# A change to a kernel

A Trainium2 kernel in Tile. Each change is traced through the code before it is run; then its result is given, and at the end why.

## The inputs

From the reference program:

~~~python
D_MODEL = 1024
BATCH = 1
SEQ = 512
DEPTH = 2
DEC_BATCH = 8
DEC_SEQ = 8
PAST_LEN = 4096
PAGE_SIZE = 128
N_EVEN = (DEPTH + 1) // 2
N_ODD = DEPTH // 2
MIX_HALF = D_MODEL // 2
A_WIDTH = MIX_HALF
CONV_W = 3
B_KDIM = 128
B_VDIM = 128
B_HEADS = MIX_HALF // B_VDIM
C_KDIM = 128
C_VDIM = 128
C_HEADS = MIX_HALF // C_VDIM
D_HDIM = 64
D_HEADS = MIX_HALF // D_HDIM
D_WIDTH = D_HEADS * D_HDIM
D_W_RANK = 64
D_A_RANK = 64
D_G_RANK = 128
D_FF = ((8 * D_MODEL // 3 + 127) // 128) * 128
N_MEM = 256
X_HEADS = 4
X_HDIM = D_MODEL // X_HEADS
CHUNK = 64
NORM_EPS = 1e-6
RWKV_GN_EPS = 64e-5
ROPE_BASE = 10000.0
EVEN_SIZES = (A_WIDTH, A_WIDTH, A_WIDTH, B_HEADS * B_KDIM, B_HEADS * B_KDIM, B_HEADS * B_VDIM, B_HEADS * B_VDIM)
C_SIZES = (C_HEADS * C_KDIM, C_HEADS * C_KDIM, C_HEADS * C_VDIM, C_HEADS * C_VDIM)
D_SIZES = (D_WIDTH, D_WIDTH, D_WIDTH, D_W_RANK, D_A_RANK, D_G_RANK)
EVEN_IN = sum(EVEN_SIZES)
C_IN = sum(C_SIZES)
D_IN = sum(D_SIZES)
ODD_IN = C_IN + D_IN
~~~

The reference program's inputs, by name, type and shape:

~~~text
x_prompt: float32 [1, 512, 1024]
x_sample: float32 [8, 8, 1024]
state_conv: float32 [1, 8, 2, 512]
state_hgrn: float32 [1, 8, 4, 128, 128]
state_ret: float32 [1, 8, 4, 128, 128]
state_rwkv: float32 [1, 8, 8, 64, 64]
state_shift: float32 [1, 8, 1792]
cache_mem_k: float32 [2, 8, 256, 4, 256]
cache_mem_v: float32 [2, 8, 256, 4, 256]
mem_prompt: float32 [1, 256, 1024]
ffn1_norm: float32 [2, 1024]
ffn1_w_gu: float32 [2, 1024, 5632]
ffn1_w_down: float32 [2, 2816, 1024]
mix_norm: float32 [2, 1024]
even_w_in: float32 [1, 1024, 3584]
even_w_out: float32 [1, 1024, 1024]
conv_w: float32 [1, 3, 512]
hgrn_lb: float32 [2, 512]
hgrn_gnorm: float32 [1, 512]
odd_w_in: float32 [1, 1024, 3840]
odd_w_out: float32 [1, 1024, 1024]
ret_gnorm: float32 [1, 512]
rwkv_mu: float32 [1, 1792]
rwkv_w0: float32 [1, 512]
rwkv_w2: float32 [1, 64, 512]
rwkv_a0: float32 [1, 512]
rwkv_a2: float32 [1, 64, 512]
rwkv_g2: float32 [1, 128, 512]
rwkv_k_k: float32 [1, 512]
rwkv_k_a: float32 [1, 512]
rwkv_r_k: float32 [1, 8, 64]
rwkv_lnx_g: float32 [1, 512]
rwkv_lnx_b: float32 [1, 512]
xattn_norm: float32 [2, 1024]
mem_norm: float32 [2, 1024]
xattn_wq: float32 [2, 1024, 1024]
xattn_wkv: float32 [2, 1024, 2048]
xattn_wo: float32 [2, 1024, 1024]
ffn2_norm: float32 [2, 1024]
ffn2_w_gu: float32 [2, 1024, 5632]
ffn2_w_down: float32 [2, 2816, 1024]
final_norm: float32 [1024]
~~~

## The kernel

This version passes the check below. Parts that the changes do not touch are left out, as marked.

~~~python
import math
from contextlib import ExitStack
import ml_dtypes
import numpy as np
import concourse.bass as bass
import concourse.tile as tile
from concourse import mybir
F32 = mybir.dt.float32
F32R = mybir.dt.float32r
U8 = mybir.dt.uint8
BF16 = mybir.dt.bfloat16
AF = mybir.ActivationFunctionType
# ... lines 13 to 20 left out
T = TP + NB * TS
# ... lines 22 to 30 left out
IN_SHAPES = {
# ... lines 32 to 37 left out
    'odd_w_in': (1, 1024, 3840), 'odd_w_out': (1, 1024, 1024), 'ret_gnorm': (1, 512), 'rwkv_mu': (1, 1792),
# ... lines 39 to 122 left out
class Net:
    def __init__(self, ctx, tc, a, o):
# ... lines 125 to 127 left out
        self.wp = sb("weights", 2)
        self.kp = sb("chunks", 1)
        self.sp = sb("small", 4)
        self.dp = ctx.enter_context(tc.tile_pool(name="dram", bufs=1, space=bass.MemoryType.DRAM))
        self.pd = ctx.enter_context(tc.tile_pool(name="pd", bufs=2, space=bass.MemoryType.PSUM))
        self.pm = ctx.enter_context(tc.tile_pool(name="pm", bufs=4, space=bass.MemoryType.PSUM))
        self.bufs = dict(m=7, g0=6, g1=6, t0=3, t1=3)
        self.n = 0
        self.tmp = 't'
        self.lane = 0
# ... lines 138 to 140 left out
    def ct(self, tag, dt=F32):
        if tag in ('g', 't'):
            tag += str(self.lane)
        return self.kp.tile([P, T], dt, tag=tag, bufs=self.bufs[tag], name=self.nm(tag))
    def ct2(self, lane, dt=F32):
        return self.kp.tile([P, 2, T], dt, tag=f"x{lane}", bufs=4, name=self.nm("x"))
    def pair(self, dt=F32):
        return self.kp.tile([P, 2, T], dt, tag="y", bufs=6, name=self.nm("y"))
    def two(self, paired, dt=F32R):
        if not paired:
            return self.ct('m', dt), self.ct('m', dt)
        t = self.pair(dt)
        return t[:, 0], t[:, 1]
    def tt(self):
        return self.ct(self.tmp)
    def small(self, w, dt=F32, tag=None, bufs=4):
        if tag == 'S0':
            return self.sp.tile([P, w], dt, tag=tag, bufs=bufs, name=self.nm("S0"))
        return self.sp.tile([P, w], dt, tag=f"{tag or 's'}_{w}_{self.lane}", bufs=bufs, name=self.nm("s"))
    def psd(self):
        return self.pd.tile([P, 2, 512], F32, tag="d", name=self.nm("pd"))
    def psm(self, lane=None):
        lane = self.lane if lane is None else lane
        return self.pm.tile([P, 512], F32, tag=f"m{lane}", bufs=2, name=self.nm("pm"))
    @staticmethod
    def v2(ap):
        return ap.rearrange("p (a n) -> p a n", a=2)
# ... lines 168 to 188 left out
    def setup_rest(self):
        nc, a = self.nc, self.a
        vecs = [self.load_vecs('a', ['mix_norm', 'xattn_norm', 'mem_norm', 'ffn2_norm', 'final_norm', 'conv_w', 'hgrn_lb',
                                     'hgrn_gnorm', 'ret_gnorm'], nc.sync),
# ... lines 193 to 195 left out
        def rest():
            for turn in vecs:
                turn()
            lv = self.ct('m').bitcast(BF16)[:, :8 * P]
# ... lines 200 to 208 left out
    def raw(self):
        return self.wp.tile([P, 2048], F32, tag="raw", bufs=2, name=self.nm("raw"))
# ... lines 211 to 227 left out
    def load_vecs(self, tag, names, queue):
        nc, a = self.nc, self.a
        raw = self.ct('m')[:, :P]
        vec = self.cp.tile([P, 16 if tag == 'n' else P], F32, tag=f"vc{tag}", name=f"vec{tag}")
        r = 0
        for n in names:
# ... lines 234 to 238 left out
            queue.dma_start(raw[r:r + k], ap)
            self.vo[n] = (vec, r)
            r += k
        def turn():
            ps = self.psd()[:, 0]
            nc.tensor.transpose(ps[:, :r], raw[:r], self.ident[:r, :r])
            nc.scalar.copy(vec[:, :r], ps[:, :r])
        return turn
    def vec(self, name, i, n=1):
        t, o = self.vo[name]
        return t[:, o + i:o + i + n]
    def unit(self, *srcs, ksplit=False):
# ... lines 251 to 253 left out
        raw = self.raw()[:, :nk * cols].rearrange("p (k f) -> p k f", k=nk)
        c = 0
        for s in srcs:
            nc.sync.dma_start(raw[:, :, c:c + s.shape[1]], s.rearrange("(k p) f -> p k f", p=P))
            c += s.shape[1]
        out = []
        if ksplit:
            for k in range(0, nk, nk // 2):
                h = self.wp.tile([P, nk // 2, cols], F32R, tag="wh", bufs=3, name=self.nm("wh"))
                l = self.wp.tile([P, nk // 2, cols], F32R, tag="wl", bufs=3, name=self.nm("wl"))
                nc.scalar.copy(h, raw[:, k:k + nk // 2])
                nc.vector.tensor_sub(l, raw[:, k:k + nk // 2], h.bitcast(F32))
                out.append((h, l))
            return out
        step = 1024 // nk // P * P
        for c in range(0, cols, step):
            n = nk * step
            h = self.wp.tile([P, 1024], F32R, tag="wh", bufs=3, name=self.nm("wh"))
            l = self.wp.tile([P, 1024], F32R, tag="wl", bufs=3, name=self.nm("wl"))
            h, l = (t[:, :n].rearrange("p (k f) -> p k f", k=nk) for t in (h, l))
            nc.scalar.copy(h, raw[:, :, c:c + step])
            nc.vector.tensor_sub(l, raw[:, :, c:c + step], h.bitcast(F32))
            out += [(h[:, :, m:m + P], l[:, :, m:m + P]) for m in range(0, step, P)]
        return out
    def mm3(self, w, xin):
        nc = self.nc
        wh, wl = w
        ps = self.psd()
        nk = len(xin)
        for k, (xh, xl) in enumerate(xin):
            for w, xs in ((wh, (xh, xl)), (wl, (xh,))):
                for xi, x in enumerate(xs):
                    for hf in range(2):
                        nc.tensor.matmul(
                            ps[:, hf, :TH], w[:, k], x[:, hf * TH:(hf + 1) * TH],
                            start=(k == 0 and w is wh and xi == 0), stop=(k == nk - 1 and w is wl))
        return ps[:, :, :TH]
    def product(self, ps, w, x, more=False):
        (wh, wl), (xh, xl) = w, x
# ... lines 293 to 301 left out
    def form_hi(self, xf, f, j, src, g=None):
# ... lines 303 to 305 left out
        else:
            self.nc.scalar.activation(h, src, AF.Identity, scale=g)
# ... lines 308 to 313 left out
    def token_blocks(self, c, name, base):
# ... lines 315 to 317 left out
        g, x = self.vec(name, base + c), self.xT[:, c]
# ... lines 319 to 321 left out
    def token_sums(self, xf):
        nc, (name, base) = self.nc, self.xg
        x = [[self.xT[:, c, hs] for hs in (slice(0, TH), slice(TH, T))] for c in range(KD)]
        g = [self.vec(name, base + c) for c in range(KD)]
        d, four = {}, range(4)
        def first():
            xf.update({f: self.token_tiles(f, False) for f in ('T1', 'T2', 'T4')})
            d['t'] = [self.v2(self.ct('g1')) for _ in four]
            for j in four:
                nc.vector.tensor_sub(d['t'][j][:, 0], x[2 * j][1], x[2 * j][0])
                nc.scalar.activation(d['t'][j][:, 0], d['t'][j][:, 0], AF.Identity, scale=g[2 * j])
# ... lines 333 to 363 left out
    def split(self, x, tag='y'):
# ... lines 365 to 367 left out
        else:
            h, l = self.ct(tag, F32R), self.ct(tag, F32R)
# ... lines 370 to 372 left out
    def norm_chunk(self, c, name, base, squares=True):
        nc = self.nc
        x = self.xT[:, c]
        g = self.vec(name, base + c)
        if c == 0:
            self.xn = []
            self.acc = self.kp.tile([P, T], F32, tag="acc", bufs=1, name=self.nm("acc"))
        if name[:3] == 'ffn':
            self.token_blocks(c, name, base)
        elif name != 'final_norm':
            t = self.ct2(c % 2, F32R)
            h, l = t[:, 0], t[:, 1]
            nc.scalar.activation(h, x, AF.Identity, scale=g)
            nc.vector.scalar_tensor_tensor(l, x, g, h.bitcast(F32), ALU.mult, ALU.subtract)
            self.xn.append((h, l))
        else:
# ... lines 389 to 391 left out
            nc.scalar.activation(h, x, AF.Identity, scale=g)
            self.xn.append(h)
        if squares:
            self.square(c, nc.vector if name == 'final_norm' and c == KD - 1 else nc.gpsimd)
    def square(self, c, eng):
        nc, x = self.nc, self.xT[:, c]
        sq = self.tt() if c else self.acc
# ... lines 399 to 404 left out
        ps = self.psm()
        for i, t0 in enumerate(self.TOK):
            self.nc.tensor.matmul(ps[:, i * g:(i + 1) * g], sq[:, t0:t0 + P], rhs)
        return ps[:, :5 * g]
    def inv_rms(self, sq, rhs, scale, eps):
        ps = self.column_sums(sq, rhs)
        rs = self.small(ps.shape[1])
        self.rsqrt(rs, ps, scale, eps)
        return rs
    def rsqrt(self, rs, x, scale, eps):
# ... lines 415 to 417 left out
        if scale is None:
            nc.vector.tensor_scalar(ms, x, 1e-24, None, ALU.max)
            nc.scalar.activation(st, ms, AF.Sqrt)
        else:
            nc.scalar.activation(st, x, AF.Sqrt, scale=scale, bias=eps)
            nc.vector.tensor_scalar(ms, x, scale, eps, ALU.mult, ALU.add)
# ... lines 424 to 426 left out
        nc.vector.tensor_scalar(t, t, -0.5, 1.5, ALU.mult, ALU.add)
        nc.vector.tensor_mul(rs, rs, t)
    def inv_rms_all(self, sq, lhsT, scale, eps, out, t, paired=False):
        nc = self.nc
        ps = [self.psm(1 if paired else None), self.psm(1 if paired else None)]
# ... lines 432 to 434 left out
        for hf, hs in enumerate(half):
            nc.scalar.activation(t[:, hs], ps[hf][:, :TH], AF.Ln, scale=scale, bias=self.eps[:, int(eps != EPS):][:, :1])
        nc.scalar.activation(out, t, AF.Exp, scale=-0.5)
        nc.vector.scalar_tensor_tensor(t, out, -0.5 * scale, out, ALU.mult, ALU.mult)
        for hf, hs in enumerate(half):
            nc.vector.scalar_tensor_tensor(t[:, hs], ps[hf][:, :TH], eps / scale, t[:, hs], ALU.add, ALU.mult)
        nc.vector.scalar_tensor_tensor(out, t, 1.5, out, ALU.add, ALU.mult)
        return out
    def norm_finish(self, paired=False):
        self.rstd = self.kp.tile([P, T], F32, tag="rstd", bufs=1, name=self.nm("rstd"))
        self.inv_rms_all(self.acc, self.cst('one').to_broadcast([P, P]), 1.0 / D, EPS, self.rstd, self.tt(),
                         paired)
    def ffn(self, l, which, nxt, begin=None, then=None):
# ... lines 448 to 451 left out
        def loads():
            rest.append(then())
# ... lines 454 to 457 left out
        def gate_up(m0, hid, downs):
            z = []
            half = lambda n, t: self.v2(z[n])[:, t]
            rs = lambda t: self.v2(self.rstd)[:, t]
            def gate(n, t, a, b, s):
                if not z:
                    z.extend(self.ct('g') for _ in range(2))
                if t is None:
                    nc.vector.tensor_mul(self.v2(z[n]), a, self.v2(self.rstd))
# ... lines 467 to 471 left out
            def gated(n=None):
                for t in z if n is None else z[n:n + 1]:
                    nc.scalar.activation(t, t, AF.Silu)
                for t in z if n is None else z[n:n + 1]:
                    nc.gpsimd.tensor_mul(t, t, self.rstd)
            def up(n, t, a, b, s):
                if t is None:
                    nc.vector.tensor_mul(self.v2(z[n]), a, self.v2(z[n]))
# ... lines 480 to 484 left out
            def done():
                for t in z:
                    hid.append(self.split(t, next(tags)))
            wg, wu = gu[:, m0 * P:(m0 + 2) * P], gu[:, (KF + m0) * P:(KF + m0 + 2) * P]
            if m0 == 0:
                ts = [lambda n=n: steps[n]() for n in range(8)]
                st.plain(wg, x, gate, [[ts[0]], [ts[1]], [], [ts[2], lambda: gated(0)]], {2: finish, 3: loads} if then else {1: finish}, False)
                st.plain(wu, x, up, [[], [lambda: gated(1), ts[3]], [ts[4]], [ts[5]]], {}, True)
                st.waiting += [(9, ts[6]), (10, done), (11, ts[7])]
                return
            st.seven(wg, x, gate, gated, 3, 10, downs[0], {})
            st.seven(wu, x, up, done, 5, 9, downs[1], {6: lambda: rest.pop()()} if then and m0 == 2 else {})
        def down(c0, c1, hid, last):
            def add(m, ps):
                self.add_x(m, ps, 0.5)
                return (lambda: nxt(m)) if last else None
            return [st.full(dn[c0 * P:c1 * P, m * P:(m + 1) * P], hid, c1 - c0, m, add) for m in range(KD)]
        parts = [(0, 2), (2, 6), (6, 10), (10, 14), (14, 18), (18, 22)]
        left = []
        for c0, c1 in parts:
            hid = []
            at = [{5: 1}, {1: 1, 4: 1}, {1: 1, 4: 1}, {0: 1, 2: 1, 4: 1}] if left else [{}, {}]
            at = [{k: [left.pop(0) for _ in range(n)] for k, n in d.items()} for d in at]
            for m0 in range(c0, c1, 2):
                gate_up(m0, hid, at[m0 - c0:m0 - c0 + 2])
            left = down(c0, c1, hid, c1 == KF)
        st.tail(left, 2)
        st.prime()
        if begin:
            begin()
        x.update(self.xf)
        steps.extend(self.token_sums(x))
        st.emit()
    def col_scale(self, ps):
        t = self.tt()
        self.nc.vector.tensor_mul(self.v2(t), ps, self.v2(self.rstd))
        return t
    def half_tanh(self, ps):
        nc = self.nc
        z, t = self.tt(), self.tt()
        nc.vector.tensor_mul(self.v2(z), ps, self.v2(self.rstd_h))
        nc.scalar.activation(t, z, AF.Tanh)
        return z, t
    def silu_of(self, ps):
        z, t = self.half_tanh(ps)
        out = self.ct('m')
        self.nc.vector.scalar_tensor_tensor(out, t, 1.0, z, ALU.add, ALU.mult)
        return out
    def half_rstd(self):
        self.rstd_h = self.kp.tile([P, T], F32, tag="acc", bufs=1, name=self.nm("rh"))
        self.nc.scalar.mul(self.rstd_h, self.rstd, 0.5)
    def token_major(self, x, tag, scale=None, sample=True):
        nc = self.nc
        ps = self.psm()
        if not isinstance(x, list):
            x = [x[:, c * P:min(T, (c + 1) * P)] for c in range(5)]
        for c in range(4):
            if isinstance(x[c], tuple):
                for r, half in enumerate(x[c]):
                    nc.tensor.matmul(ps[r * 64:(r + 1) * 64, c * P:(c + 1) * P], half, self.ident)
            else:
                nc.tensor.transpose(ps[:, c * P:(c + 1) * P], x[c], self.ident)
        v = self.ct(tag)
        if scale is None:
            nc.scalar.copy(v[:, :TP], ps)
        else:
            nc.scalar.activation(v[:, :TP], ps, AF.Identity, scale=scale[0])
        return (v, self.token_major_s(x[4], scale)) if sample else v
    def token_major_s(self, x, scale=None):
        nc = self.nc
        ps = self.psm()
        nc.tensor.transpose(ps[:64, :P], x, self.ident)
        v = self.small(P, tag="tok", bufs=3)
        if scale is None:
            nc.scalar.copy(v[:64], ps[:64, :P])
        else:
            nc.scalar.activation(v[:64], ps[:64, :P], AF.Identity, scale=scale[1])
        return v
    def linear_heads(self, h, att, atts, qh, ktok, kstok, vtok, vstok, dec, dec_s, s_in, s_out, p_out):
        nc = self.nc
        o = self.ct('g')
        S = None
        for c in range(4):
            cs = slice(c * P, (c + 1) * P)
            ps = self.psm()
            nc.tensor.matmul(ps[:, :P], vtok[:, cs], att[:, cs], start=True, stop=(c == 0))
            if c:
                nc.tensor.matmul(ps[:, :P], S, qh[:, cs], start=False, stop=True)
            nc.scalar.copy(o[:, cs], ps[:, :P])
            pu = self.psm()
            nc.tensor.matmul(pu[:, :P], ktok[:, cs], vtok[:, cs])
            Sn = self.small(P, tag="S", bufs=2)
            if c == 0:
                nc.vector.tensor_copy(Sn, pu[:, :P])
            else:
                nc.vector.scalar_tensor_tensor(Sn, S, dec(c), pu[:, :P], ALU.mult, ALU.add)
            S = Sn
        nc.sync.dma_start(p_out, S)
        s0 = []
        for hf in range(2):
            s0.append(self.small(512, tag="S0", bufs=2).rearrange("p (b v) -> p b v", b=4))
            nc.sync.dma_start(s0[hf], s_in[hf * 4:(hf + 1) * 4].rearrange("b k v -> k b v"))
        ps = self.psm()
        nc.tensor.matmul(ps[:, :64], vstok[:64], atts[:64])
        pi = self.psm()
        for b in range(NB):
            nc.tensor.matmul(pi[:, b * TS:(b + 1) * TS], s0[b // 4][:, b % 4], qh[:, TP + b * TS:TP + (b + 1) * TS])
        nc.scalar.copy(o[:, TP:], ps[:, :64])
        nc.vector.tensor_add(o[:, TP:], o[:, TP:], pi[:, :64])
        shp = [64, 4, P]
        for hf in range(2):
            bs = slice(hf * 4, (hf + 1) * 4)
            vm = self.ct('g')[:64, :512].rearrange("p (b v) -> p b v", b=4)
            nc.gpsimd.tensor_mul(vm, vstok[:64].unsqueeze(1).to_broadcast(shp),
                                 self.cst('bm')[:64, bs].unsqueeze(2).to_broadcast(shp))
            pu = self.psm()
            nc.tensor.matmul(pu, kstok[:64], vm.rearrange("p b v -> p (b v)"))
            if isinstance(dec_s, float):
                nc.gpsimd.tensor_scalar(s0[hf], s0[hf], dec_s, None, ALU.mult)
            else:
                nc.gpsimd.tensor_mul(s0[hf], s0[hf], dec_s[:, bs].unsqueeze(2).to_broadcast([P, 4, P]))
            sv = s0[hf].rearrange("p b v -> p (b v)")
            nc.vector.tensor_add(sv, sv, pu)
            nc.sync.dma_start(s_out[bs].rearrange("b k v -> k b v"), s0[hf])
        return o
    def head_norm(self, o, gn, sg):
        nc = self.nc
        sq = self.ct('g')
        nc.scalar.activation(sq, o, AF.Square)
        rs = self.inv_rms_all(sq, self.cst('one').to_broadcast([P, P]), 1.0 / P, EPS, self.ct('g'), self.tt())
        nc.vector.scalar_tensor_tensor(o, o, gn, rs, ALU.mult, ALU.mult)
        nc.vector.tensor_mul(sg, o, sg)
        return sg
    def gla(self, h, q, f, k, vt):
        nc, a, o_ = self.nc, self.a, self.o
        vtok, vstok = vt
        R, att = self.ct('g'), self.ct('g')
        for li in range(8):
            s = LEVELS[li - 1] if li else 0
            n = T if s <= 4 else TP
            if li:
                w = lambda t: t[:, :n].rearrange("p (b two s) -> p b two s", two=2, s=s)
                Z = self.ct('g')
                zv, qv, kv, fv, rv = w(Z), w(q), w(k), w(f), w(R)
                nc.vector.tensor_mul(zv[:, :, 1], qv[:, :, 1], fv[:, :, 1])
                if s == 1:
                    nc.scalar.copy(zv[:, :, 0], kv[:, :, 0])
                else:
                    nc.vector.tensor_mul(zv[:, :, 0], kv[:, :, 0], rv[:, :, 0])
            zl, zr = (Z, Z) if li else (k, q)
            ps = self.psm()
            for c in range(4):
                cs = slice(c * P, (c + 1) * P)
                nc.tensor.matmul(ps[:, cs], zl[:, cs], zr[:, cs])
            c4 = lambda t: t.rearrange("p (c n) -> p c n", c=4)
            if li:
                m = self.level[:, li]
                nc.vector.copy_predicated(c4(att[:, :TP]), m.unsqueeze(1).to_broadcast([P, 4, P]), c4(ps))
            else:
                nc.vector.tensor_mul(c4(att[:, :TP]), self.ident.unsqueeze(1).to_broadcast([P, 4, P]), c4(ps))
            if s <= 4:
                pss = self.psm()
                nc.tensor.matmul(pss[:64, :64], zl[:, TP:], zr[:, TP:])
                if li:
                    nc.vector.copy_predicated(att[:64, TP:], m[:64, :64], pss[:64, :64])
                else:
                    nc.vector.tensor_mul(att[:64, TP:], self.ident[:64, :64], pss[:64, :64])
            if li:
                shp = [P, n // (2 * s), s]
                if s == 1:
                    nc.scalar.activation(rv[:, :, 1], fv[:, :, 0], AF.Copy, scale=0.0, bias=1.0)
                    nc.scalar.copy(rv[:, :, 0], fv[:, :, 1])
                else:
                    nc.vector.tensor_mul(rv[:, :, 0], rv[:, :, 0], fv[:, :, 1, s - 1:s].to_broadcast(shp))
                nc.gpsimd.tensor_mul(fv[:, :, 1], fv[:, :, 1], fv[:, :, 0, s - 1:s].to_broadcast(shp))
        nc.vector.tensor_mul(q, q, f)
# ... lines 661 to 666 left out
    def even_mixer(self, filler, nxt):
# ... lines 668 to 670 left out
        self.half_rstd()
        xn = self.xn
        w_in, w_out = a['even_w_in'][0], a['even_w_out'][0]
        lb = self.cp.tile([P, 5, 4], F32, name="lb")
        a0, a1 = self.vec('hgrn_lb', 0, 4), self.vec('hgrn_lb', 4, 4)
# ... lines 676 to 683 left out
        nc.vector.tensor_scalar(c1, mx, -0.5, 0.5, ALU.mult, ALU.add)
        nc.vector.tensor_scalar(c0, mx, 0.5, 0.5, ALU.mult, ALU.add)
        nc1 = e0
        nc.vector.tensor_scalar(nc1, mx, 0.5, -0.5, ALU.mult, ALU.add)
        col = lambda g, h: w_in[:, g * 512 + h * P:g * 512 + (h + 1) * P]
        def proj(h):
            self.lane = h % 2
            uf, uq = self.unit(col(4, h), col(3, h))
            _, t = self.half_tanh(self.mm3(uf, xn))
            fk = self.pair()
            f, k = fk[:, 0], fk[:, 1]
            nc.vector.tensor_scalar(f, t, c1[:, h:h + 1], c0[:, h:h + 1], ALU.mult, ALU.add)
            nc.vector.tensor_scalar(k, t, nc1[:, h:h + 1], c1[:, h:h + 1], ALU.mult, ALU.add)
            q = self.silu_of(self.mm3(uq, xn))
            ui, ug = self.unit(col(5, h), col(6, h))
            vt = self.token_major(self.col_scale(self.mm3(ui, xn)), 'm')
            sg = self.silu_of(self.mm3(ug, xn))
            return q, f, k, vt, sg
        def mix(h, q, f, k, vt, sg):
            self.lane = h % 2
            heads.append(self.head_norm(self.gla(h, q, f, k, vt), self.vec('hgrn_gnorm', h), sg))
        heads = []
        mix(0, *proj(0))
        mix(1, *proj(1))
        p = proj(2)
        self.lane = 1
# ... lines 710 to 712 left out
        st = self.vec('state_conv', 0, 64).rearrange("p (b t c) -> p b t c", b=NB, t=2)
        for hp in range(2):
            uv, uc, ub = (self.unit(w_in[:, g * 512 + hp * 256:g * 512 + (hp + 1) * 256]) for g in (0, 2, 1))
            for j in range(2):
                ch = 2 * hp + j
                v = self.col_scale(self.mm3(uv[j], xn))
                c = self.col_scale(self.mm3(uc[j], xn))
                ext = self.tt()
# ... lines 721 to 728 left out
                cv = self.tt()
                w = [self.vec('conv_w', 4 * i + ch) for i in range(3)]
                nc.scalar.activation(cv[:, :TP], ext[:, :TP], AF.Identity, scale=w[0])
                nc.scalar.activation(s8(cv), xs[:, :, :TS], AF.Identity, scale=w[0])
                for i in (1, 2):
                    nc.vector.scalar_tensor_tensor(cv[:, :TP], ext[:, i:i + TP], w[i], cv[:, :TP], ALU.mult, ALU.add)
                    nc.vector.scalar_tensor_tensor(s8(cv), xs[:, :, i:i + TS], w[i], s8(cv), ALU.mult, ALU.add)
                b = self.col_scale(self.mm3(ub[j], xn))
                y = self.tt()
                nc.vector.tensor_mul(y, b, cv)
                y_a[ch] = self.split(y)
        ps = self.psm()
# ... lines 741 to 745 left out
        mix(2, *p)
        self.lane = 0
        self.out_proj(w_out[:512], [y_a[c] for c in range(4)], None)
        p = proj(3)
        self.lane = 0
        mem = filler()
        next(mem), next(mem)
        mix(3, *p)
        self.lane = 0
# ... lines 755 to 757 left out
    def out_proj(self, w, ys, nxt):
        cols = 256 if len(ys) > 1 else 1024
        for c0 in range(0, D, cols):
            for j, u in enumerate(self.unit(w[:, c0:c0 + cols])):
                c = c0 // P + j
                self.add_x(c, self.mm3(u, ys), 1.0)
                if nxt:
                    nxt(c)
    def rope(self, ps, out):
        nc = self.nc
        t, sw = self.tt(), self.tt()
        nc.vector.tensor_mul(self.v2(t), ps, self.v2(self.cosr))
        nc.scalar.copy(self.v2(sw)[:64], ps[64:])
        nc.scalar.copy(self.v2(sw)[64:], ps[:64])
# ... lines 772 to 774 left out
    def retention(self, h, q, k, vt):
        nc, a, o_ = self.nc, self.a, self.o
        gam = 1.0 - 2.0 ** (-5 - h)
        c4 = lambda t: t[:, :TP].rearrange("p (c n) -> p c n", c=4)
        shp = [P, 4, P]
        qd = self.small(P, tag="wa", bufs=1)
        nc.sync.dma_start(qd, a['c_blob'][:, COFF['qdec'][0] + h * P:COFF['qdec'][0] + (h + 1) * P])
        nc.vector.tensor_mul(c4(q), c4(q), qd.unsqueeze(1).to_broadcast(shp))
        qs = q[:, TP:].rearrange("p (b i) -> p b i", b=NB)
        nc.vector.tensor_mul(qs, qs, qd[:, :TS].unsqueeze(1).to_broadcast([P, NB, TS]))
        ps = self.psm()
        for c in range(4):
            cs = slice(c * P, (c + 1) * P)
            nc.tensor.matmul(ps[:, cs], k[:, cs], q[:, cs])
        att = self.ct('g')
        nc.vector.scalar_tensor_tensor(c4(att), c4(ps), self.cst('kinv')[:, h:h + 1],
                                       self.msk('tri').unsqueeze(1).to_broadcast(shp), ALU.mult, ALU.mult)
        pss = self.psm()
        nc.tensor.matmul(pss[:64, :64], k[:, TP:], q[:, TP:])
        nc.vector.scalar_tensor_tensor(att[:64, TP:], pss[:64, :64], self.cst('kinv_s')[:64, h:h + 1],
                                       self.msk('s8')[:64, 64:], ALU.mult, ALU.mult)
        ktok, kstok = self.token_major(k, 'g', (self.cst('kdec')[:, h:h + 1], self.cst('kdec_s')[:64, h:h + 1]))
        return self.linear_heads(h, att, att[:, TP:], q, ktok, kstok, vt[0], vt[1], lambda c: gam ** 128, gam ** 8,
                                 a['state_ret'][0, :, h], o_['ret_s'][0, :, h], o_['ret_p'][0, 0, h])
    def shift_mix(self, ps, ci, dst):
        nc = self.nc
        e, d = self.tt(), self.tt()
        nc.vector.tensor_mul(self.v2(e), ps, self.v2(self.rstd))
        nc.vector.tensor_sub(d[:, 1:], e[:, :T - 1], e[:, 1:])
        s8 = lambda t: t[:, TP:].rearrange("p (b t) -> p b t", b=NB)
        st = self.vec('state_shift', 0, 112).rearrange("p (b c) -> p b c", b=NB)
        nc.vector.tensor_scalar(d[:, :1], e[:, :1], -1.0, None, ALU.mult)
        nc.vector.tensor_sub(s8(d)[:, :, 0], st[:, :, ci], s8(e)[:, :, 0])
        if dst is None:
            dst = self.kp.tile([P, T], F32, tag="rstd", bufs=1, name="sgd")
        nc.vector.scalar_tensor_tensor(dst, d, self.vec('rwkv_mu', ci), e, ALU.mult, ALU.add)
# ... lines 811 to 813 left out
    def halves(self, lhsT, rhs):
        out = []
        for hf in range(2):
            ps = self.psm()
            self.nc.tensor.matmul(ps[:, :TH], lhsT, rhs[:, hf * TH:(hf + 1) * TH])
            out.append((slice(hf * TH, (hf + 1) * TH), ps[:, :TH]))
        return out
    Q = (slice(0, 64), slice(64, 128))
    def prep(self, j, w_in):
        col = lambda g: w_in[:, 2048 + g * 512 + j * P:2048 + g * 512 + (j + 1) * P]
        ur, uk = self.unit(col(0), col(1))
        uv, = self.unit(col(2))
        rk = self.pair() if j >= 2 else None
        r, kd = (self.ct('g'), self.ct('g')) if rk is None else (rk[:, 0], rk[:, 1])
        v = self.ct('m')
        for ci, u, t in ((j, ur, r), (4 + j, uk, kd), (8 + j, uv, v)):
            self.shift_mix(self.mm3(u, self.xn), ci, t)
        return r, kd, v
    def inv_norm(self, sq, out, ms, t):
        nc = self.nc
        for hs, ps in self.halves(self.cst('bo64'), sq):
            nc.vector.tensor_scalar(ms[:, hs], ps, 1e-24, None, ALU.max)
        nc.scalar.activation(t, ms, AF.Ln)
        nc.scalar.activation(out, t, AF.Exp, scale=-0.5)
        nc.vector.scalar_tensor_tensor(t, out, -0.5, out, ALU.mult, ALU.mult)
        nc.vector.tensor_mul(t, t, ms)
        nc.vector.scalar_tensor_tensor(out, t, 1.5, out, ALU.add, ALU.mult)
    def decays(self, j, r, kd, v):
        nc = self.nc
        vec = lambda n: self.vec('rwkv_' + n, j)
# ... lines 844 to 849 left out
        for hs, ps in self.halves(wa[:64], self.la[:64]):
            nc.scalar.activation(lw[:, hs], ps, AF.Tanh, scale=0.5, bias=self.lh[:, j:j + 1])
        nc.vector.tensor_scalar(lw, lw, LOG_DECAY / 2, LOG_DECAY / 2, ALU.mult, ALU.add)
        for hs, ps in self.halves(wa[64:], self.la[64:]):
            nc.scalar.activation(a[:, hs], ps, AF.Tanh, scale=0.5, bias=self.lh[:, 4 + j:5 + j])
        nc.vector.tensor_scalar(a, a, 0.5, 0.5, ALU.mult, ALU.add)
        nc.scalar.activation(kk, kd, AF.Identity, scale=vec('k_k'))
# ... lines 857 to 859 left out
        nc.vector.tensor_scalar(G, a, -1.0, vec('k_a'), ALU.add, ALU.mult)
        nc.vector.scalar_tensor_tensor(tk, G, 1.0, kd, ALU.add, ALU.mult)
        nc.gpsimd.tensor_mul(a, a, kk)
        nc.vector.tensor_tensor_scan(G, self.msk('reset'), lw, 0.0, ALU.mult, ALU.add)
# ... lines 864 to 866 left out
        nc.scalar.activation(G, G, AF.Exp, scale=-1.0)
# ... lines 868 to 875 left out
        nc.vector.scalar_tensor_tensor(bonus, r, vec('r_k'), tk, ALU.mult, ALU.mult)
        for hs, ps in self.halves(self.cst('bo64'), bonus):
# ... lines 878 to 883 left out
    def slots(self, n):
        return self.slot[self.lane][n]
# ... lines 886 to 895 left out
        ps = self.psm()
# ... lines 897 to 911 left out
    def blocks(self, A, X, work):
# ... lines 913 to 918 left out
        for b in range(1, 4):
            nc.vector.scalar_tensor_tensor(diag, ab[:, b], m4[:, b:b + 1], diag, ALU.mult, ALU.add)
# ... lines 921 to 968 left out
    def delta(self, j, d):
# ... lines 970 to 1000 left out
        vt = lambda c, q: vp[q.start // 64][:, c * 64:(c + 1) * 64]
# ... lines 1002 to 1006 left out
        ps = self.psm()
# ... lines 1008 to 1012 left out
        self.nine(lambda c, q: (full(Aak, c), vt(c, q)), lambda cs, ps: nc.scalar.copy(M[:, cs], ps))
        kv = S('t0')
        ps = self.pairs(8, lambda c, q: (full(kt, c), vt(c, q)), self.psm())
# ... lines 1016 to 1034 left out
        for c in range(8):
            e = E[:, c:c + 1]
            if c:
# ... lines 1038 to 1043 left out
                nc.vector.scalar_tensor_tensor(zk, z, e, kv[:, c * 64:(c + 1) * 64], ALU.mult, ALU.add)
# ... lines 1045 to 1048 left out
            nc.vector.scalar_tensor_tensor(nxt, pz, e, zk, ALU.mult, ALU.add)
            for q in Q:
                out = po[q, c * 64:(c + 1) * 64]
                nc.tensor.matmul(out, vt(c, q), full(Ark, c), start=True, stop=False)
# ... lines 1053 to 1056 left out
        ps = self.psm()
# ... lines 1058 to 1062 left out
        ps = self.psm()
# ... lines 1064 to 1071 left out
        ps = self.pairs(1, lambda _, q: (ut[:, 64:], self.ident[:, q]), self.psm())
        for par, q in enumerate(Q):
            nc.vector.tensor_add(U[par][q, TP:], U[par][q, TP:], ps[q])
        ps = self.psm()
        for q in Q:
            nc.tensor.matmul(ps[q, :64], vt(8, q), full(Ark, 8), start=True, stop=False)
            nc.tensor.matmul(ps[q, :64], half(U, 8, q), full(Arb, 8), start=False, stop=True)
        nc.vector.tensor_add(o[:, TP:], ps[:, :64], ut[:, :64])
        ps = self.psm()
        shp = [64, NB, 64]
        for n, (lhs, src, x) in enumerate(((k8, vp, S('x1')), (bt[:, TP:], U, S('x3')))):
            x = x[:, :TP]
            for par, q in enumerate(Q):
                nc.gpsimd.tensor_mul(x[q].rearrange("p (b v) -> p b v", b=NB),
                                     src[par][q, TP:].unsqueeze(1).to_broadcast(shp),
                                     self.cst('bm')[q].unsqueeze(2).to_broadcast(shp))
            for q in Q:
                nc.tensor.matmul(ps[q], lhs[q], x[q], start=(n == 0), stop=(n == 1))
        nc.vector.tensor_add(s0, s0, ps)
        s3 = s0.rearrange("p (b v) -> p b v", b=NB)
        nc.gpsimd.tensor_mul(s3, s3, E[:, 8:].unsqueeze(2).to_broadcast([P, NB, 64]))
        ps = self.psm()
        for g in range(4):
            nc.tensor.transpose(ps[:, g * P:(g + 1) * P], s0[:, g * P:(g + 1) * P], self.ident)
        nat = S('x1')
        nc.scalar.copy(nat[:, :TP], ps)
        for b2 in range(2):
            for par in range(2):
                nc.sync.dma_start(self.state_rows(o_['rwkv_s'], j, b2, par), nv(nat)[Q[b2], :, par])
        d['o'] = o
    def delta_out(self, j, d):
        nc = self.nc
        o, S = d['o'], self.slots
        g2 = self.small(P, tag="wa", bufs=1)
        nc.sync.dma_start(g2, self.a['rwkv_g2'][0, :, j * P:(j + 1) * P])
        vec = lambda n: self.vec('rwkv_' + n, j)
        for hs, ps in self.halves(self.cst('bo64'), o):
            nc.vector.scalar_tensor_tensor(o[:, hs], ps, -1.0 / 64, o[:, hs], ALU.mult, ALU.add)
        sq = S('x0')
        nc.scalar.activation(sq, o, AF.Square)
        rs = self.inv_rms_all(sq, self.cst('bo64'), 1.0 / 64, GN_EPS, S('x1'), S('x2'))
        nc.vector.scalar_tensor_tensor(o, o, vec('lnx_g'), rs, ALU.mult, ALU.mult)
        nc.vector.scalar_tensor_tensor(o, o, vec('lnx_b'), d['bonus'], ALU.add, ALU.add)
        y = self.ct('m')
        for hs, ps in self.halves(g2, self.sgd):
            nc.vector.tensor_mul(y[:, hs], o[:, hs], ps)
        return y
    def odd_mixer(self, filler, nxt):
        nc, a, o = self.nc, self.a, self.o
        self.tmp = 't'
        self.lane = 0
        self.norm_finish()
        self.half_rstd()
        xn = self.xn
# ... lines 1126 to 1132 stand in the diff
            tabs.append(t)
        self.cosr, self.sinr = tabs
        col = lambda g, h: w_in[:, g * 512 + h * P:g * 512 + (h + 1) * P]
        ys = []
        raw, ds, yd = {}, {}, {}
        self.slot = [{}, {}]
        def proj(h):
            uq, uk = self.unit(col(0, h), col(1, h))
            qk = self.pair()
            q = self.rope(self.mm3(uq, xn), qk[:, 0])
            k = self.rope(self.mm3(uk, xn), qk[:, 1])
            uv, ug = self.unit(col(2, h), col(3, h))
            vt = self.token_major(self.col_scale(self.mm3(uv, xn)), 'm')
            return q, k, vt, self.silu_of(self.mm3(ug, xn))
        def mix(h, q, k, vt, sg):
            ys.append(self.head_norm(self.retention(h, q, k, vt), self.vec('ret_gnorm', h), sg))
        def low_rank():
            self.sh = self.cp.tile([P, 126], F32, tag="edge", bufs=1, name="sh")
            self.lh = self.cp.tile([P, 8], F32, name="lh")
            nc.scalar.mul(self.lh[:, :4], self.vec('rwkv_w0', 0, 4), 0.5)
            nc.scalar.mul(self.lh[:, 4:], self.vec('rwkv_a0', 0, 4), 0.5)
            self.la = self.kp.tile([P, T], F32, tag="acc", bufs=1, name="la")
            uw, = self.unit(w_in[:, 3584:3712])
            self.shift_mix(self.mm3(uw, xn), 12, self.la)
            nc.scalar.activation(self.la[:64], self.la[:64], AF.Tanh)
        def gate():
            ug, = self.unit(w_in[:, 3712:3840])
            self.sgd = self.shift_mix(self.mm3(ug, xn), 13, None)
            nc.scalar.activation(self.sgd, self.sgd, AF.Tanh, scale=0.5)
            nc.vector.tensor_scalar(self.sgd, self.sgd, 0.5, 0.5, ALU.mult, ALU.add)
            ps = self.psm()
            nc.tensor.transpose(ps[:126, :P], self.sh, self.ident)
            sht = self.small(P, tag="tok", bufs=3)
            nc.scalar.copy(sht[:126], ps[:126, :P])
            nc.sync.dma_start(o['shift_p'][0, 0].rearrange("(c p) -> c p", p=P), sht[:14])
            nc.sync.dma_start(o['shift_s'][0].rearrange("b (c p) -> (b c) p", p=P), sht[14:126])
        def decay(j):
            self.slot[j] = {f't{i}': self.ct('t') for i in range(3)}
# ... lines 1171 to 1187 stand in the diff
            self.lane = n
            wide = [self.ct2(n) for _ in range(4)]
            self.slot[n].update({f'x{i}': wide[i // 2][:, i % 2] for i in range(8)})
            self.slot[n].update({f't{i}': self.ct('t') for i in range(3)})
        for pair in ((0, 1), (2, 3)):
            for j in pair:
                self.lane = j % 2
                self.delta(j, ds[j])
            for j in pair if pair[0] == 0 else ():
                self.lane = j % 2
                ds[j + 2] = self.decays(j + 2, *raw[j + 2])
            for j in pair:
                self.lane = j % 2
                yd[j] = self.delta_out(j, ds[j])
        self.lane = 0
        self.out_proj(w_out[:512], ys, None)
        self.run(filler())
        self.out_proj(w_out[512:], [self.split(yd[j]) for j in range(4)], nxt)
    def mem_stats(self):
        nc = self.nc
        raw = self.raw()
        nc.sync.dma_start(raw.rearrange("p (m d) -> p m d", m=2), self.a['mem_prompt'][0].rearrange("(m p) d -> p m d", p=P))
        ss = self.small(2)
        junk = [self.tt(), self.tt()]
        parts = self.small(4)
        for m in range(2):
            for hf in range(2):
                nc.scalar.activation(junk[hf][:, :512], raw[:, m * D + hf * 512:m * D + (hf + 1) * 512], AF.Square,
                                     accum_out=parts[:, 2 * m + hf:2 * m + hf + 1])
        pv = parts.rearrange("p (m h) -> p m h", m=2)
        nc.vector.tensor_add(ss, pv[:, :, 0], pv[:, :, 1])
        self.mem_rs = self.cp.tile([P, 2], F32, name="mem_rs")
        self.rsqrt(self.mem_rs, ss, 1.0 / D, self.eps[:, 0:1])
    def wkv(self, l):
        nc, a, o = self.nc, self.a, self.o
        raw = self.raw()
        nc.sync.dma_start(raw.rearrange("p (m d) -> p m d", m=2), a['mem_prompt'][0].rearrange("(m p) d -> p m d", p=P))
        mem = []
        for c in range(0, KD, 4):
            ps = self.psd()
            for k in range(4):
                for m in range(2):
                    nc.tensor.transpose(ps[:, k // 2, (k % 2 * 2 + m) * P:(k % 2 * 2 + m + 1) * P],
                                        raw[:, m * D + (c + k) * P:m * D + (c + k + 1) * P], self.ident)
            for k in range(4):
# ... lines 1233 to 1235 left out
                ks, g = slice(k % 2 * MEM, (k % 2 + 1) * MEM), self.vec('mem_norm', l * KD + c + k)
                nc.scalar.activation(h[:, ks], ps[:, k // 2, ks], AF.Identity, scale=g)
                nc.vector.scalar_tensor_tensor(lo[:, ks], ps[:, k // 2, ks], g, h[:, ks].bitcast(F32), ALU.mult,
                                               ALU.subtract)
                mem.append((h[:, ks], lo[:, ks]))
            yield
        w = a['xattn_wkv'][l]
        for u in range(8):
# ... lines 1244 to 1254 left out
            for m in range(2):
                nc.scalar.activation(st[:, m * 256:(m + 1) * 256], ps[:, m, :256], AF.Identity,
                                     scale=self.mem_rs[:, m:m + 1])
# ... lines 1258 to 1260 left out
    def load_keys(self, src):
        raw = self.raw().rearrange("p (m d) -> p m d", m=2)
        self.nc.sync.dma_start(raw, src.rearrange("(m p) h d -> p m (h d)", p=P))
        return raw
    def load_values(self, src):
        out = []
        for m in range(2):
            t = self.ct2(m)[:, :, :512]
            self.nc.sync.dma_start(t, src[m * P:(m + 1) * P].rearrange("m (g h) d -> m g (h d)", g=2))
            out.append(t)
        return lambda m, c, n: out[m][:, c // 4, (c % 4) * P:(c % 4) * P + n]
    def keys_T(self, raw, tag, split=False):
        nc = self.nc
        out = []
        for g in range(2):
            kt = self.wp.tile([P, 1024], F32R if split else F32, tag=tag, bufs=3, name=self.nm("kt"))
            ps = self.psd()
            for i in range(4):
                for m in range(2):
                    c = 2 * i + g
                    nc.tensor.transpose(ps[:, i // 2, (i % 2) * MEM + m * P:(i % 2) * MEM + (m + 1) * P],
                                        raw[:, m, c * P:(c + 1) * P], self.ident)
            if split:
                lo = [self.ct('t1', F32R)[:, :512] for _ in range(2)] if g else [
# ... lines 1285 to 1288 left out
                out.append((kt, lo))
            else:
                nc.scalar.copy(kt[:, :512], ps[:, 0])
                nc.vector.tensor_copy(kt[:, 512:], ps[:, 1])
                out.append(kt)
# ... lines 1294 to 1299 left out
        nc.vector.tensor_reduce(mx, ps, AX.X, ALU.max, negate=True)
        nc.scalar.activation(dst, ps, AF.Exp, bias=mx, accum_out=sm)
# ... lines 1302 to 1306 left out
    def xattn(self, l, nxt):
        nc, a, o = self.nc, self.a, self.o
        self.tmp = 't'
        self.lane = 0
        self.norm_finish()
        rs = self.ct('t')
        nc.scalar.mul(rs, self.rstd, 1.0 / 16)
        q = []
        qs = self.ct('t')[:, :512].rearrange("p (c t) -> p c t", c=KD)
        for m0 in range(0, KD, 2):
            u = self.unit(a['xattn_wq'][l][:, m0 * P:(m0 + 2) * P])
            for j in range(2):
                t = self.ct('g')
                nc.vector.tensor_mul(self.v2(t), self.mm3(u[j], self.xn), self.v2(rs))
                nc.gpsimd.tensor_copy(qs[:, m0 + j], t[:, TP:])
                q.append([x[:, :TP] for x in self.two(m0 < 6)])
                self.split_to(*q[-1], t[:, :TP])
        kt = self.keys_T(self.load_keys(o['mem_k_p'][l, 0]), "wl", True)
        raw = self.load_keys(o['mem_v_p'][l, 0])
        v = []
        for m in range(2):
            v.append([self.ct2(m, F32R)[:, :, :512] for _ in range(2)])
            self.split_to(*v[m], raw[:, m].rearrange("p (g d) -> p g d", g=2))
        pairs = ((0, 0), (0, 1), (1, 0))
        out = {}
        def prompt_head(h):
            self.lane = 0
            pr = [self.ct('g')[:, :512].rearrange("p (t m) -> p t m", t=2) for _ in range(2)]
# ... lines 1335 to 1343 left out
            for m in range(2):
# ... lines 1345 to 1347 left out
                pT.append([self.ct('g', F32R)[:, :TP], self.ct('t', F32R)[:, :TP]])
                self.split_to(*pT[m], ps)
            for d in range(2):
# ... lines 1351 to 1356 left out
                out[c] = self.two(h > 0) if c != 1 else (self.ct('m', F32R), self.ct('g1', F32R))
                self.split_to(*(t[:, :TP] for t in out[c]), ps)
        so = []
        def sample_group(b):
            self.lane = 1
# ... lines 1362 to 1369 left out
            pr = self.ct('g')
# ... lines 1371 to 1383 left out
            if j == 0:
                so.append(self.small(512, tag="S0", bufs=2)[:, :MEM])
                nc.vector.tensor_scalar(so[g], ps, r, None, ALU.mult)
            else:
                nc.vector.scalar_tensor_tensor(so[g], ps, r, so[g], ALU.mult, ALU.add)
# ... lines 1389 to 1392 left out
        self.lane = 1
# ... lines 1394 to 1401 left out
        self.lane = 0
        xs = [out[c] for c in range(KD)]
        for m0 in range(0, KD, 2):
            u = self.unit(a['xattn_wo'][l][:, m0 * P:(m0 + 2) * P])
            for j in range(2):
                self.add_x(m0 + j, self.mm3(u[j], xs), 1.0)
                nxt(m0 + j)
    def add_x(self, c, ps, s):
        x = self.v2(self.xT[:, c])
        self.nc.vector.scalar_tensor_tensor(x, ps, s, x, ALU.mult, ALU.add)
# ... lines 1412 to 1416 left out
    def finish(self):
        nc, o = self.nc, self.o
        self.lane = 0
        rs = self.inv_rms(self.acc, self.cst('one'), 1.0 / D, self.eps[:, 0:1])
        for i, t0 in enumerate((0, 128, 256, 384, 512)):
            n = min(P, T - t0)
            col = rs[:, i:i + 1]
            if i in (2, 3):
                self.lane = 3 - i
# ... lines 1426 to 1429 left out
            for c in range(KD):
                nc.tensor.transpose(ps[c // 4][:n, (c % 4) * P:(c % 4 + 1) * P], self.xn[c][:, t0:t0 + n], self.ident)
            y = self.ct2(i % 2)[:, :, :512] if i < 4 else self.raw()[:, :D].rearrange("p (a d) -> p a d", a=2)
# ... lines 1433 to 1436 left out
            nc.scalar.activation(y[:n, 0], ps[0][:n], AF.Identity, scale=col[:n])
# ... lines 1438 to 1441 left out
class Stream:
# ... lines 1443 to 1445 left out
        self.last, self.waiting, self.pending = {}, [], []
# ... lines 1447 to 1454 left out
    def entry(self, form, run, hook=None):
        if 'n' not in form:
            form.update(n=len(self.forms), tag=RING[len(self.forms) % 2])
            self.forms.append(form)
        form['last'] = len(self.entries)
        self.entries.append(dict(form=form, run=run, hook=hook, posts=self.pending))
        self.pending = []
        return len(self.entries) - 1
    def load(self, u):
        src = u['src']
        nk = src.shape[0] // P
        raw = self.net.raw()[:, :nk * 256].rearrange("p (k f) -> p k f", k=nk)
        self.nc.sync.dma_start(raw, src.rearrange("(k p) f -> p k f", p=P))
        u['raw'] = raw
    def sums(self, u, step):
        net, eng = self.net, self.nc.vector
        v = u['raw'].rearrange("p (j two) f -> p two j f", two=2)
# ... lines 1472 to 1476 left out
        f[n] = net.ct('t1' if step else 'g')[:, :512].rearrange("p (j f) -> p j f", f=P)
# ... lines 1478 to 1481 left out
    def seven(self, src, x, put, done, early, late, downs, hooks):
        nc, net = self.nc, self.net
        u = dict(src=src, steps=0, parts={}, first=len(self.forms))
        self.units.append(u)
        d = {}
        bank = lambda n, lane: d.setdefault(n, (net.psm(lane) if lane < 2 else net.psd()[:, 0])[:, :TH])
        def p1():
            s, s_ = (net.v2(net.ct('t0')) for _ in range(2))
# ... lines 1490 to 1500 left out
        self.waiting = [(q - 7, fn) for q, fn in self.waiting]
        self.waiting += posts
        for i, (f, b, lane) in enumerate(order):
            def run(w, f=f, b=b, lane=lane):
                more = b in d
                net.product(bank(b, lane), w, x[f], more)
# ... lines 1507 to 1512 left out
    def plain(self, src, x, put, posts, hooks, single):
        net = self.net
        u = dict(src=src, steps=4, first=len(self.forms))
        self.units.append(u)
        for n in range(2):
            d = {}
            for k in range(2):
                def make(tag, n=n, k=k):
                    v = u['raw'].rearrange("p (j two) f -> p two j f", two=2)
# ... lines 1522 to 1534 left out
                                self.nc.tensor.matmul(d['ps'][t][:, :TH], (wh, wh, wl)[i][:, j], xs[i == 1][:, j],
                                                      start=(k + j + i == 0), stop=(k == 1 and j == 3 and i == 2))
                e = self.entry(dict(make=make), run, hooks.get(2 * n + k))
                self.entries[e]['posts'] += posts[2 * n + k]
            if single:
                for t in range(2):
                    self.pending.append(lambda n=n, d=d, t=t: put(n, t, d['ps'][t][:, :TH], None, None))
            else:
                self.pending.append(lambda n=n, d=d: put(n, None, d['pd'][:, :, :TH], None, None))
    def full(self, src, xin, nk, m, add):
        nc, net = self.nc, self.net
        d = dict(src=src)
        def make(tag):
            return self.form(d['raw'], tag)
# ... lines 1549 to 1558 left out
        return dict(d=d, form=dict(make=make, down=d), run=run, add=lambda: add(m, d['ps'][:, :, :TH]))
    def load_down(self, d):
# ... lines 1561 to 1563 left out
        d['raw'] = t
    def place(self, job):
        self.downs.append(job['d'])
        self.entry(job['form'], job['run'])
        self.pending.append(job['add'])
    def tail(self, jobs, mid):
        for job in jobs[:2]:
            e = self.entry(job['form'], lambda w, r=job['run']: r(w, 0, mid))
            self.downs.append(job['d'])
# ... lines 1573 to 1575 left out
        for job in jobs[2:]:
            self.downs.append(job['d'])
            self.entry(job['form'], job['run'])
        e = len(self.entries) - len(jobs)
        for i, job in enumerate(jobs):
            if i < len(jobs) - 1:
                self.entries[e + i + 1]['posts'].append(job['add'])
            else:
                self.final = job['add']
# ... lines 1585 to 1640 left out
        after = lambda name, l: lambda c: n.norm_chunk(c, name, l * KD)
# ... lines 1642 to 1663 left out
~~~

## The check

Each version is built for the chip and then run in the instruction-level simulator with its race detector on. The run must end, and the outputs must be finite and agree with the reference within bounds. A version can fail by a data race, a semaphore race, a deadlock, NaN or inf, wrong values, a read of memory that it has not written, or a refusal by the build. The simulator fills memory that was never written with NaN and refuses most reads of bytes that still belong to an earlier tile. Tile gives a tile its slot at its first write; tiles of one tag take their slots in the order in which the code first writes them, while other ready work may be reordered; a deadlock over slots is found when the kernel is built. The race detector takes semaphore waits and drains, with what follows from them, as order. Queue order serves between TensorE's matmuls and transposes, except in the row-tile case below; on another engine it does not order a compute instruction's write after an earlier compute instruction's read, whatever the distance. It also counts as data races, when nothing orders them, two engines on one PSUM bank and 32-partition quadrant, reads included; two matmuls from different row tiles of one tiling mode into one bank and quadrant; and two Pool instructions in which different Q7 cores both read or both write the same 16 partitions, the cores being counted from each operand's start partition. A wait on an engine's compute instruction covers its earlier compute instructions. Most reads of SBUF or PSUM bytes last written under another tensor's name are refused, padding included.

## Change 1, to the kernel above

~~~diff
--- before.py
+++ after.py
@@ -1126,7 +1126,7 @@
         w_in, w_out = a['odd_w_in'][0], a['odd_w_out'][0]
         tabs = []
         for n in range(2):
-            self.lane = n
+            self.lane = 1
             t = self.ct('g')
             nc.sync.dma_start(t, a['c_rope'][:, n * T:(n + 1) * T])
             nc.vector.tensor_mul(t, t, self.rstd)
@@ -1171,17 +1171,23 @@
             self.slot[j].update({f'g{i}': self.ct('g') for i in range(2, 6)})
             ds[j] = self.decays(j, *raw[j])
             self.slot[j].update(g0=raw[j][0], g1=raw[j][1])
-        for h in range(4):
-            self.lane = h % 2
+        for h in range(2):
+            self.lane = h
             mix(h, *proj(h))
         self.lane = 0
+        low_rank()
+        raw[0] = self.prep(0, w_in)
+        decay(0)
+        self.lane = 1
+        for h in (2, 3):
+            mix(h, *proj(h))
+        raw[1] = self.prep(1, w_in)
+        decay(1)
+        self.lane = 0
         ys = [self.split(y) for y in ys]
-        low_rank()
-        for j in range(4):
+        for j in (2, 3):
             self.lane = j % 2
             raw[j] = self.prep(j, w_in)
-            if j < 2:
-                decay(j)
         self.lane = 0
         gate()
         for n in range(2):
~~~

### Trace

1. The diff, hunk by hunk.
 - Hunk 1: both rope tables are allocated with `self.lane = 1`, so they take two `g1` slots instead of one `g0` and one `g1`.
 - Hunk 2a: the head loop becomes heads 0 and 1 only, on lanes 0 and 1.
 - Hunk 2b: `low_rank()`, `raw[0] = self.prep(0, w_in)` and `decay(0)` move ahead of heads 2 and 3, on lane 0. Tags touched, among others: `acc`, `t0`, `g0`, `m`, `d` (PSUM, two slots), `m0`.
 - Hunk 2c: heads 2 and 3 both run on lane 1, followed by `prep(1)` and `decay(1)` there. Tags, among others: `g1`, `t1`, `m1`, `m`, `y`, `d`.
 - Hunk 2d: the split of `ys` comes after that, and the prep loop covers only j = 2, 3.

2. Rope tables in `g1`. `g1` has 6 slots; two are held until the rope calls of head 3, leaving 4. A mix on lane 1 takes, in order of first write, `att`, `ktok`, `o`, `vm`, `vm`, `sq`, and the `rs` output. Could the second `vm` starve? `att`, `ktok`, `o` and the first `vm` fill the four. `ktok` is last read in the c loop (`nc.tensor.matmul(pu[:, :P], ktok[:, cs], vtok[:, cs])`), and `att` by `nc.tensor.matmul(ps[:, :64], vstok[:64], atts[:64])`. Both stand before the second `vm` and need no later `g1` tile. `sq` and `rs` then find the slots of `att`, `ktok` and the `vm`s. This suspicion closes.

3. `g0` after `decay(0)`. `prep(0)` takes `r, kd` from `g0` (j < 2) and `decay(0)` takes `g2` to `g5`: 2 + 4 = 6 of 6. Does a later user of `g0` come before `delta`? Heads 2 and 3 run with `self.lane = 1`, and `prep(2)`, `prep(3)` use `self.pair()`. None of the printed lines between asks for `g0`.

4. `g1` after head 3. `prep(1)` and `decay(1)` take 2 + 4 = 6. The tables are last read in head 3's rope and the mix temporaries end with `head_norm`, whose result is `sg`, an `m` tile. All six can come free before those first writes need them, so far as this tag goes.

5. `acc`, which has `bufs=1`. Two tiles of it meet here. First, `self.rstd_h = self.kp.tile([P, T], F32, tag="acc", bufs=1, ...)` in `half_rstd`, called near the top of `odd_mixer`. Second, `self.la = self.kp.tile([P, T], F32, tag="acc", bufs=1, name="la")` in `low_rank`. Question: is `rstd_h` still wanted when `la` is first written? `proj` ends with `self.silu_of(self.mm3(ug, xn))`, which calls `half_tanh`, which runs `nc.vector.tensor_mul(self.v2(z), ps, self.v2(self.rstd_h))`. Before the change all four heads came ahead of `low_rank()`. Now heads 2 and 3 come after it. The release of `rstd_h` depends on all its readers, so the first write of `la` must wait for the gate multiplications of heads 2 and 3.

6. That alone is not yet a cycle: those multiplications do not read `la`, and other ready work may be reordered ahead. The question is whether heads 2 and 3 can get their slots while `la` is stuck. The first write of `la` is the last printed arithmetic of `shift_mix`: `nc.vector.scalar_tensor_tensor(dst, d, self.vec('rwkv_mu', ci), e, ALU.mult, ALU.add)`. It reads `e` and `d`, both from `self.tt()`, so tag `t0`, 3 slots. While it waits, `e` and `d` of chunk 12 hold 2 of the 3.

7. Next in code order, `prep(0)` on the same lane 0, three trips:
 - ci = 0 (`r`): `mm3` takes a `d` PSUM slot; `e` takes the third `t0` slot and reads the PSUM, which can then be released. `d` needs a fourth `t0` slot: blocked, since the first two are freed only by the write of `la` and the third is read by the blocked subtraction.
 - ci = 4 (`kd`): `mm3` fills one `pd` slot. Its `e` must be first written after the blocked `d`: blocked, so this PSUM tile stays held.
 - ci = 8 (`v`): `mm3` fills the other `pd` slot and its `e` is blocked likewise.
 `self.pd` has `bufs=2` and `psd()` uses the single tag `d`, for both lanes. Both slots are now held.

8. Heads 2 and 3 then. `proj(2)` starts with `q = self.rope(self.mm3(uq, xn), qk[:, 0])`, and `mm3` calls `self.psd()`. Its first matmul needs a `d` slot, and the first writes of tag `d` go in code order behind the tiles of `prep(0)`. No slot is free. The gate product of head 2 also goes through `mm3`, so `tensor_mul` with `rstd_h` in heads 2 and 3 cannot run.

9. Closing the ring: `la` waits for `rstd_h`'s last readers in heads 2 and 3; they wait for a `d` slot; the `d` slots wait for `e` of `kd` and `v`; those wait for a `t0` slot; `t0` waits for the write of `la`. Could something break it? Switching to lane 1 moves `t`, `g` and `psm` tags, but neither `psd` nor `acc` carries a lane. The third `t0` slot was counted as available, and earlier `t0` tiles of head 0 were granted as free. Had anything else held them, it would be tighter. Lines 811-813 of `shift_mix` are left out; the wait rests on the printed write into `dst`, ahead of them.

10. Does priority ordering allow heads 2 and 3 to overtake on `d`? Their tiles come later in the one tag, so their first writes stay behind `prep(0)`'s. Independently, `decay(0)` needs `la` through `self.halves(wa[:64], self.la[:64])`, so it waits too.

11. Remaining places, briefly. `rstd` is re-tagged only in `gate()`, which still stands after `prep(2)` and `prep(3)`, the last readers of `self.rstd` in the printed part; no further fault there. The `m` tag (7 slots) holds at most `sg0`, `sg1`, `v` of `prep(0)`, and a head's `vt` and `sg` at once, with room for the next. `S0` stays two-deep without a lane, as heads run one after another.

12. Weighing. Data hazards are ordered by the generated semaphores, so no race or stale read arises from the moved calls. The single-slot `acc` is asked for by `la` before the last readers of `rstd_h` are placed, and the `t0` and `d` counts (3 and 2) leave no route around. The cycle follows from the slot order on every schedule, and a slot deadlock is found at build time. The forecast is a deadlock over slots.

Verdict before the run: it deadlocks (chance of passing: 3 in 100).

### Result

The version deadlocked.

~~~text
DeadlockException: Deadlock detected!
Tile x3328_22198 (needed by I-22209, InstDMACopy from kernel.py::981) is waiting for a slot of tag 'x0' of pool 'chunks' (bufs=4); all of that tag's slots are held by x2918_19472, x2926_19542, x2932_19606, x2938_19670.
Tile x3335_22205 (needed by I-22742, InstDMACopy from kernel.py::981) is waiting for a slot of tag 'x1' of pool 'chunks' (bufs=4); all of that tag's slots are held by x2922_19507, x2929_19574, x2935_19638, x2940_19677.
Tile s3461_23275 (needed by I-23276, InstDMACopy from kernel.py::845) is waiting for a slot of tag 'wa_128_0' of pool 'small' (bufs=1); all of that tag's slots are held by s3104_20691.
Tile s3203_21359 (needed by I-21360, InstDMACopy from kernel.py::781) is waiting for a slot of tag 'wa_128_1' of pool 'small' (bufs=1); all of that tag's slots are held by s3142_21001.
Tile S03224_21417 (needed by I-21418, InstDMACopy from kernel.py::586) is waiting for a slot of tag 'S0' of pool 'small' (bufs=2); all of that tag's slots are held by S03163_21059, S03164_21061.
Tile la_20424 (needed by I-20486, InstTensorScalarPtr from kernel.py::810) is waiting for a slot of tag 'acc' of pool 'chunks' (bufs=1); all of that tag's slots are held by rh2946_19696.
Tile t03090_20560 (needed by I-20562, InstTensorTensor from kernel.py::803) is waiting for a slot of tag 't0' of pool 'chunks' (bufs=3); all of that tag's slots are held by t03075_20480, t03076_20481, t03089_20559.
Tile raw3188_21231 (needed by I-21232, InstDMACopy from kernel.py::257) is waiting for a slot of tag 'raw' of pool 'weights' (bufs=2); all of that tag's slots are held by raw3127_20873, raw3176_21107.
Tile pd3121_20761 (needed by I-20762, InstMatmult from kernel.py::287) is waiting for a slot of tag 'd' of pool 'pd' (bufs=2); all of that tag's slots are held by pd3091_20568, pd3094_20626.
[cut]
~~~

## Trying a fix

Steps 5 to 9 found this: `la_20424` waits for `acc`, held by `rh2946_19696`; `t03090_20560` and `pd3121_20761` complete the ring. Heads 2 and 3 need half of `rstd` without a tile: multiplying by 0.5 inside `half_tanh` supplies it and keeps the new order.

~~~diff
--- before.py
+++ after.py
@@ -523,5 +523,5 @@
         nc = self.nc
         z, t = self.tt(), self.tt()
-        nc.vector.tensor_mul(self.v2(z), ps, self.v2(self.rstd_h))
+        nc.vector.scalar_tensor_tensor(self.v2(z), ps, 0.5, self.v2(self.rstd), ALU.mult, ALU.mult)
         nc.scalar.activation(t, z, AF.Tanh)
         return z, t
@@ -531,7 +531,4 @@
         self.nc.vector.scalar_tensor_tensor(out, t, 1.0, z, ALU.add, ALU.mult)
         return out
-    def half_rstd(self):
-        self.rstd_h = self.kp.tile([P, T], F32, tag="acc", bufs=1, name=self.nm("rh"))
-        self.nc.scalar.mul(self.rstd_h, self.rstd, 0.5)
     def token_major(self, x, tag, scale=None, sample=True):
         nc = self.nc
@@ -669,5 +666,4 @@
         self.tmp = 't'
         self.norm_finish()
-        self.half_rstd()
         xn = self.xn
         w_in, w_out = a['even_w_in'][0], a['even_w_out'][0]
@@ -1122,5 +1118,4 @@
         self.lane = 0
         self.norm_finish()
-        self.half_rstd()
         xn = self.xn
         w_in, w_out = a['odd_w_in'][0], a['odd_w_out'][0]
~~~

`la` then waits only for the norm's `acc`, read in `norm_finish`. `rstd` already lives until `prep(3)`, so no tile is added, and halving is exact. Risk: `m` holds four `ys` and two `v`, likely plus a bonus tile per decay, which is 8 against 7; the split of `ys` needs none of these and can run ahead. A left-out reader of `rstd_h` is unlikely. Passing is likelier than not. Chance of passing: 77 in 100.

The patched version passed the check.

The build now ends and the check passes, so the ring over `acc` is gone and nothing behind it blocks. The patch cures it for the check and keeps the whole new order; it was not run on a chip. Dropping `half_rstd` from `even_mixer` was not tested alone, and the odd ring did not involve it. "`rstd` already lives until `prep(3)`" falls short: `gate()` still reads it. The bonus tiles were a guess at left-out lines. Another place, not tried: a tag of its own for `la`, space permitting.

## Why change 1 failed

The deciding rule: a slot returns only after all accessors of its tile, and tiles of one tag are first written in code order. Before the change all four heads preceded `low_rank()`, so every gate product that read `rstd_h` stood ahead of `la`, and none of them needed a `d` slot held behind a waiting `shift_mix`.

On a chip. The build stops while the instructions are being ordered, so no program exists and nothing reaches a chip.

The trace in hindsight. The verdict before the first run was right, by the true cause. Steps 5 to 8 decided it.

Step 11 is false twice. It calls `prep(2)` and `prep(3)` "the last readers of `self.rstd` in the printed part"; `gate()` reads it later, in its own `shift_mix`, by `nc.vector.tensor_mul(self.v2(e), ps, self.v2(self.rstd))`, before `dst` is written. It counts `m` as "at most `sg0`, `sg1`, `v` of `prep(0)`, and a head's `vt` and `sg`", 5; during head 3 `sg2` is held too, 6 of 7 by the printed lines alone.

Steps 2 to 4, on `g0` and `g1`, were not settled by the first message. The patched version leaves those tags and their order as they were and passes, so their conclusion that these tags do not deadlock holds. Step 9 names left-out lines but does not rest on them.

To carry over. When a block is moved ahead of work and first writes a tile whose tag has no free slot (with `bufs=1`, any earlier tile still in use), list every later accessor of the tile that must give up its slot. Then check whether those accessors need the result of the stuck write, or a slot that is held behind it, such as one of a shared PSUM tag.
